# A change to a kernel

A Trainium2 kernel in raw Bass. Each change is traced through the code before it is run; then its result is given, and at the end why.

## The inputs

From the reference program:

~~~python
D_MODEL = 1024
BATCH = 1
SEQ = 256
DEPTH = 2
N_MIXERS = 2
N_MLA_LAYERS = (DEPTH + 1) // 2
N_SB_LAYERS = DEPTH // 2
BLOCK_Q = 128
EPS = 1e-6
MLA_HEADS = 8
MLA_Q_LORA = 384
MLA_KV_LORA = 256
MLA_NOPE = 128
MLA_ROPE = 64
MLA_V = 128
ROPE_THETA = 10000.0
POS_OFFSET_MAX = 4096
SB_HEADS = 8
SB_HEAD_DIM = D_MODEL // SB_HEADS
MEM_LEN = 256
MEM_HEADS = 4
MEM_HEAD_DIM = 128
D_FF = 4 * D_MODEL
NEG_BIG = -1e30
N_A_LAYERS = DEPTH // 2
N_B_LAYERS = DEPTH - N_A_LAYERS
ALPHA = (2.0 * DEPTH) ** 0.25
BETA = (8.0 * DEPTH) ** -0.25
LN_EPS = 1e-5
NEG_INF = -1e30
RET_HEADS = 4
RET_QK_DIM = D_MODEL // RET_HEADS
RET_V_DIM = 2 * D_MODEL // RET_HEADS
RET_CHUNK = 128
RET_IN = 2 * RET_HEADS * RET_QK_DIM + 2 * RET_HEADS * RET_V_DIM
NSA_HEADS = 16
NSA_GROUPS = 4
NSA_REP = NSA_HEADS // NSA_GROUPS
NSA_HEAD_DIM = D_MODEL // NSA_HEADS
N_BRANCH = 3
CMP_STRIDE = 16
CMP_LEN = 2 * CMP_STRIDE
CMP_HIDDEN = 256
SLC_BLOCK = 64
SLC_TOPK = 16
WINDOW = 512
Q_BLOCK = 128
def setup_inputs(seed=0):
    out = dict(first_inputs(seed))
    for name, value in second_inputs(seed + 1).items():
        if name != "x":
            out[name + "_2"] = value
    return out
def setup_inputs(seed=0):
    import zlib
    import numpy as np
    out = dict(_drawn_inputs(seed))
    spreads = {}
    factors = {'norm_mix': 3.725,
     'norm_cross': 8.0,
     'norm_mem': 7.554,
     'mla_g_q': 8.0,
     'mla_g_kv': 5.909,
     'ada_b_2': 3.32,
     'kv_ada_b_2': 29.213,
     'cmp_pe_2': 8.0,
     'cmp_b1_2': 62.566}
    for name, (base, spread) in spreads.items():
        noise = np.random.default_rng([zlib.crc32(name.encode()), seed]).standard_normal(out[name].shape)
        drawn = base * np.exp(spread * noise) if base else spread * noise
        out[name] = jnp.asarray(drawn.astype(out[name].dtype))
    for name, factor in factors.items():
        out[name] = (out[name] * factor).astype(out[name].dtype)
    return out
~~~

## The kernel

This version passes the check below. Parts that the changes do not touch are left out, as marked.

~~~python
import concourse.bass as bass
import numpy as np
from concourse import mybir
from contextlib import ExitStack
F32 = mybir.dt.float32
F32R = mybir.dt.float32r
I32 = mybir.dt.int32
U32 = mybir.dt.uint32
ALU = mybir.AluOpType
ACT = mybir.ActivationFunctionType
AX_X = mybir.AxisListType.X
P = 128
D = 1024
C = D // P
T = 256
TB = T // P
MEM = 256
D_FF = 4 * D
FF = D_FF // P
# ... lines 20 to 24 left out
NSA_H, NSA_G, NSA_D = 16, 4, 64
CMP_STRIDE, CMP_LEN, CMP_HID = 16, 32, 256
N_CMP = T // CMP_STRIDE - 1
PEER_H, N_KEYS, TOPK = 8, 128, 16
HC = PEER_H * 2
ROPE_THETA = 10000.0
EPS, LN_EPS = 1e-6, 1e-5
ALPHA = float((2.0 * DEPTH) ** 0.25)
MASKED = -1e30
LOWEST = -3.0e38
VECTOR_COLUMNS = [
    (0, "norm_mix"), (16, "norm_cross"), (32, "norm_mem"), (48, "norm_mlp"), (64, "norm_final"),
    (72, "mla_g_q"), (75, "mla_g_kv"), (128, "ln_g_2"), (160, "ln_b_2"), (192, "kv_ada_b_2"),
# ... lines 38 to 44 stand in the diff
    start, n = {}, 0
    for name, count in (("setup", 0), ("mla", 24), ("cross0", 6), ("mlp0", 16), ("sb", 12),
                        ("cross1", 6), ("mlp1", 16), ("retention", 24), ("groups", 12), ("route0", 18),
                        ("weigh0", T // 4), ("shared", 11), ("nsa", 5), ("route1", 18), ("weigh1", T // 4)):
        start[name] = n
        n += count
    return start
UNITS = first_units()
# ... lines 53 to 61 left out
PEER_TILES = [2 * 2 * FF + 16 + C + 32 + 2 * C + 16]
PEER_TILES.append(PEER_TILES[0] + 2 * P + 16)
def shape_constants():
    f = np.float32
    part = np.arange(P)
    eye = np.eye(P, dtype=f)
    iota = np.broadcast_to(np.arange(P, dtype=f), (P, P))
    q = part[:, None, None] + P * np.arange(TB)[None, :, None]
# ... lines 70 to 77 left out
    inv_col = inv_freq[(part % ROPE) % (ROPE // 2)][:, None]
    eps = np.stack([np.full(P, EPS, f), np.full(P, LN_EPS, f)], axis=1)
    keep = np.concatenate([eye, iota, np.ones((P, P), f), np.zeros((P, P), f), causal,
# ... lines 81 to 104 left out
class Count:
    def __init__(self):
        self.n = 0
    def up(self, k=1):
        self.n += k
        return self.n
def build(nc, I, out):
    with ExitStack() as ctx:
        def sb(name, shape, dt=F32):
            return ctx.enter_context(nc.sbuf_tensor(name, shape, dt))
        def sem(name):
            return ctx.enter_context(nc.semaphore(name))
        hT = sb("hT", [P, C, T])
        with ExitStack() as first_life:
            ring = first_life.enter_context(nc.sbuf_tensor("ring", [P, RING, PANEL], F32))
            xn = first_life.enter_context(nc.sbuf_tensor("xn", [P, C, T], F32))
            hot_rows = first_life.enter_context(nc.sbuf_tensor("hot_rows", [P, C, T], F32))
        tile_ring = sb("tile_ring", [P, RING, D])
        w_high = sb("w_high", [P, 2, D], F32R)
        w_low = sb("w_low", [P, 2, D], F32R)
        x_high = sb("x_high", [P, C, T], F32R)
        x_low = sb("x_low", [P, C, T], F32R)
        keep = sb("keep", [P, I["keep_const"].shape[1]])
        vecs = sb("vecs", [P, 3 * P])
        peT = sb("peT", [P, 2, CMP_LEN])
        mods = sb("mods", [P, MODS + 3 * C])
        shifts = mods[:, MODS:]
        cmp_w2 = sb("cmp_w2", [P, 2, 2, NSA_D])
        cmp_w2k = sb("cmp_w2k", [P, 2, 2, NSA_D])
        route = sb("route", [P, TB, 3, P])
# ... lines 135 to 141 stand in the diff
        ps = ctx.enter_context(nc.psum_tensor("ps", [P, 8, 512], F32))
        at = 0
        def const(n):
            nonlocal at
            at += n
            return keep[:, at - n:at]
        ident, iota, ones, zeros = const(P), const(P), const(P), const(P)
        causal = const(TB * T)
# ... lines 150 to 158 left out
        def region(start):
            pos = [start]
            def take(*dims):
                n = int(np.prod(dims))
                ap = arena[:, pos[0]:pos[0] + n]
                pos[0] += n
                assert pos[0] <= P * T
                if len(dims) == 2:
                    ap = ap.rearrange("p (a b) -> p a b", b=dims[1])
                if len(dims) == 3:
                    ap = ap.rearrange("p (a b c) -> p a b c", b=dims[1], c=dims[2])
                return ap
            take.pos = pos
            return take
# ... lines 173 to 223 left out
        score = [mem(HC, N_KEYS) for _ in range(TB)]
        comb = mem(PEER_H, TOPK * TOPK)
        equal = mem(PEER_H * TOPK, TOPK)
        top_v = mem(HC, TOPK)
        top_u = mem(HC, TOPK).bitcast(U32)
        top_i = mem(HC, TOPK)
        pick_v = mem(PEER_H, TOPK)
        pick_u = mem(PEER_H, TOPK).bitcast(U32)
        half_u = mem(2, PEER_H * TOPK).bitcast(U32)
        half_f = mem(2, PEER_H * TOPK)
        hot_row = hot_rows[:, :, :].rearrange("p a b -> p (a b)").rearrange("p (b t n) -> p b t n", b=2, n=P)
        hot_col = xn[:, :, :].rearrange("p a b -> p (a b)").rearrange("p (b t n) -> p b t n", b=2, n=P)
# ... lines 236 to 242 left out
        unit_done = sem("unit_done")
        unit_taken = sem("unit_taken")
        operand_ready = sem("operand_ready")
        dve_step = sem("dve_step")
        act_step = sem("act_step")
# ... lines 248 to 276 left out
        tile_used = sem("tile_used")
        keys_loaded = sem("keys_loaded")
        sums_open = sem("sums_open")
        high_ready = sem("high_ready")
        low_ready = sem("low_ready")
        row_high = sem("row_high")
        act_sums = sem("act_sums")
        gate_stored = sem("gate_stored")
# ... lines 285 to 292 stand in the diff
        def turned(b):
            return ps[:, (6, 3)[b % 2], :]
        def bank(u):
            return ps[:, u % BANKS, :]
        def bank2(u, n=T):
            return ps[:, u % BANKS, 0:2 * n].rearrange("p (a t) -> p a t", t=n)
        block = ctx.enter_context(nc.Block())
        @block.sync
        def _(sp):
            units = Count()
            bare = Count()
            issued = Count()
            freed = [None] * RING
            def panels(count, issue, free):
                n0 = issued.n
                issued.up(count)
                looped = count >= 2 * RING and count % RING == 0
                for i in range(RING if looped else count):
                    s = (n0 + i) % RING
# ... lines 312 to 315 left out
                if looped:
                    with sp.Fori(1, count // RING) as j:
                        for s in range(RING):
                            sp.wait_ge(*free((j - 1) * RING + s))
                            issue(j * RING + s, (n0 + s) % RING)
                    for i in range(count - RING, count):
                        freed[(n0 + i) % RING] = free(i)
            def by_unit(per_panel=1):
                u0 = units.n
                return lambda i: (unit_done, i * per_panel + (u0 + per_panel))
# ... lines 326 to 328 left out
            def columns(w, count, width=256, chunks=C):
                v = w.rearrange("(c p) n -> p c n", p=P)
                def issue(i, s):
                    sp.dma_start(ring[:, s, 0:chunks * width].rearrange("p (c n) -> p c n", n=width),
                                 v[:, :, bass.ds(i * width, width)]).then_inc(loaded[s], 16)
                panels(count, issue, by_unit())
                units.up(count)
            split, tile_freed = Count(), [None] * RING
# ... lines 337 to 342 left out
            def stream_tiles(count, issue, free=None):
                n0 = split.n
# ... lines 345 to 355 left out
            def row_tiles(w, count, free=None):
                v = w.rearrange("(i p) d -> i p d", p=P)
                stream_tiles(count, lambda i, s: sp.dma_start(tile_ring[:, s, :], v[i]).then_inc(tile_loaded[s], 16), free)
            def column_tiles(w, n_units, col=0):
                v = w.rearrange("(c p) n -> p c n", p=P)
                def issue(i, s):
                    sp.dma_start(tile_ring[:, s, :].rearrange("p (c n) -> p c n", n=P),
                                 v[:, :, bass.ds(i * P + col, P)]).then_inc(tile_loaded[s], 16)
# ... lines 364 to 426 left out
            def peer(l):
                column_tiles(I["peer_w_q_2"][l], 8)
                sp.wait_ge(unit_done, units.n - 7)
# ... lines 430 to 457 left out
            sp.wait_ge(unit_done, units.n - 7)
            sp.dma_start(b1_row, I["cmp_b1_2"].unsqueeze(0)).then_inc(b1_loaded, 16)
# ... lines 460 to 466 left out
            def issue_q(i, s):
                src = w_in[:, :, 512 * (i // 2):512 * (i // 2) + 512].rearrange("p c (e n) -> p c e n", e=2)
                dst = ring[:, s, :].rearrange("p (c r e d) -> p c r e d", r=2, e=2, d=NSA_D)
                for r in range(2):
                    for e in range(2):
                        col = P * (i % 2) + NSA_D * r
                        sp.dma_start(dst[:, :, r, e, :], src[:, :, e, col:col + NSA_D]).then_inc(loaded[s], 16)
# ... lines 474 to 494 left out
        def _(pool):
# ... lines 496 to 498 left out
                pool.dma_start(mod_tiles[:, s, :], v[i]).then_inc(mod_loaded[s], 16)
            for s in range(RING):
                load(s, s)
            with pool.Fori(1, MODS // RING) as j:
                for s in range(RING):
                    pool.wait_ge(mod_used, j * RING + (s + 1 - RING))
                    load(j * RING + s, s)
            pool.wait_ge(mod_used, MODS)
# ... lines 507 to 518 stand in the diff
            panels = Count()
            items, outs, hidden = Count(), Count(), Count()
            split = Count()
            def slot_ready(dmas=1):
                s = panels.n % RING
                panels.up()
                loads[s] += dmas
                pe.wait_ge(loaded[s], 16 * loads[s])
                return s
            def open_unit():
                u = units.n
                units.up()
                if u >= BANKS:
                    pe.wait_ge(unit_taken, u - BANKS + 1)
                return u
            def all_taken():
                pe.wait_ge(unit_taken, units.n)
            def wait_operand():
                pe.wait_ge(operand_ready, operands.up())
            def stream(count, body):
                if count >= 2 * RING and count % RING == 0:
                    s0, u0 = panels.n, units.n
                    with pe.Fori(0, count // RING) as j:
                        for k in range(RING):
                            s = (s0 + k) % RING
                            pe.wait_ge(loaded[s], j * 16 + 16 * (loads[s] + 1))
                            pe.wait_ge(unit_taken, j * RING + (u0 + k - BANKS + 1))
                            body(s, u0 + k).then_inc(unit_done, 1)
# ... lines 547 to 550 left out
                else:
                    for _ in range(count):
                        s = slot_ready()
                        u = open_unit()
                        body(s, u).then_inc(unit_done, 1)
            def feature_major(src, chunks=C):
# ... lines 557 to 587 left out
            def out_rows(count, src, dmas=1):
# ... lines 589 to 597 left out
                if count >= 2 * RING:
                    s0 = panels.n
# ... lines 600 to 614 left out
            def split_columns(count):
                n0, u0 = split.n, units.n
                with pe.Fori(0, count // BANKS) as j:
                    for k in range(2 * BANKS):
                        q, a = k // 2, k % 2
                        if a == 0:
                            pe.wait_ge(unit_taken, j * BANKS + (u0 + q - BANKS + 1))
                        pe.wait_ge(low_ready, j * (2 * BANKS) + (n0 + k + 1))
# ... lines 623 to 625 left out
                        mm.then_inc((tile_used, unit_done)[a], 1)
                split.up(2 * count)
                units.up(count)
            def split_rows(src, count):
                open_sums(src)
                n0 = split.n
                with pe.Fori(0, count // RING) as j:
                    for k in range(RING):
                        pe.wait_ge(low_ready, j * RING + (n0 + k + 1))
# ... lines 635 to 688 left out
            for i in range(3):
# ... lines 690 to 698 left out
                mm.then_inc(unit_done, 1)
            squares([range(QC), range(QC, QC + KVC)])
            wait_operand()
            for i in range(4):
# ... lines 703 to 709 left out
                mm.then_inc(unit_done, 1)
# ... lines 711 to 714 left out
                mm.then_inc(unit_done, 1)
            squares([range(C, 2 * C)])
            for i in range(2):
                s = slot_ready()
                w = ring[:, s, :].rearrange("p (c h n) -> p c h n", c=KVC, h=4)
                for pair in range(2):
# ... lines 721 to 725 left out
                    mm.then_inc(unit_done, 1)
                for b in range(TB):
# ... lines 728 to 731 left out
                    mm.then_inc(unit_done, 1)
# ... lines 733 to 735 left out
            nc.tensor.matmul(bank(u)[:, T:2 * T], rot_twice[0:ROPE, :], kpe[0:ROPE, :], start=True, stop=True).then_inc(unit_done, 1)
            for i in range(4):
                u = open_unit()
                nc.tensor.matmul(bank(u)[:, 0:T], rot, qpe[:, i, :], start=True, stop=True).then_inc(unit_done, 1)
# ... lines 740 to 752 left out
            def cross_and_mlp(l):
# ... lines 754 to 764 left out
                def weigh(h, pT, dst):
# ... lines 766 to 808 left out
            def peer(l):
# ... lines 810 to 813 left out
                for b in range(TB):
                    for i in range(4):
                        u = open_unit()
                        for k in range(4):
                            n = 4 * i + k
                            mm = nc.tensor.matmul(bank(u)[:, k * P:(k + 1) * P], pqT[:, n, b * P:(b + 1) * P],
                                                  keysT[:, n, :], start=True, stop=True)
                        mm.then_inc(unit_done, 1)
                all_taken()
                t0, n0 = l * P, split.n
                def tiles(j, begun=True):
                    for k in range(RING):
                        a = k % 2
                        pe.wait_ge(low_ready, j * RING + (n0 + k + 1))
                        if begun or k >= 2:
                            pe.wait_ge(gate_stored, j * RING + (t0 + k - 1))
                        for c in range(C):
                            mm = products(ps[:, 4 + a, 0:T], slice(c * P, (c + 1) * P), a, c, c == 0, c == C - 1)
                        mm.then_inc(act_sums, 1)
                tiles(0, begun=l > 0)
                with pe.Fori(1, P // RING) as j:
                    tiles(j)
                split.up(P)
                wait_operand()
                for b in range(TB):
                    u = open_unit()
                    for k in range(3):
                        mm = nc.tensor.transpose(bank(u)[:, k * P:(k + 1) * P], route[:, b, k, :], ident)
                    mm.then_inc(unit_done, 1)
                u0 = units.n
                assert u0 == UNITS[f"weigh{l}"]
# ... lines 845 to 851 stand in the diff
                            for t in range(4):
                                mm = nc.tensor.matmul(bank(u)[:, t * P:(t + 1) * P], hot_col[:, b, 4 * q + t, :],
                                                      hot_row[:, b, 4 * q + t, :], start=True, stop=True)
                            mm.then_inc(unit_done, 1)
                units.up(T // 4)
                all_taken()
                split_rows(gates, P)
            wait_operand()
# ... lines 860 to 863 left out
            for h in range(RET_H):
                u = open_unit()
                for kb in range(2):
                    for c in range(2):
                        n = 2 * h + c
                        mm = nc.tensor.matmul(bank(u)[:, kb * T:(kb + 1) * T - kb * P], KT[:, n, kb * P:(kb + 1) * P],
                                              QT[:, n, kb * P:T], start=c == 0, stop=c == 1)
                mm.then_inc(unit_done, 1)
                all_taken()
                for e2 in range(2):
                    u = open_unit()
                    for e in range(2):
                        col = h * RET_DV + (2 * e2 + e) * P
                        nc.tensor.matmul(bank(u)[:, e * T:(e + 1) * T], VR[:, 0, col:col + P], probT[:, 0, 0:T],
                                         start=True, stop=True)
                        mm = nc.tensor.matmul(bank(u)[:, e * T + P:(e + 1) * T], VR[:, 1, col:col + P], probT[:, 0, T:T + P],
                                              start=False, stop=True, skip_group_check=True)
                    mm.then_inc(unit_done, 1)
# ... lines 882 to 894 left out
            for c in range(2):
                for pair in range(2):
# ... lines 897 to 903 left out
                    mm.then_inc(unit_done, 1)
# ... lines 905 to 926 left out
            mm.then_inc(unit_done, 1)
# ... lines 928 to 932 left out
            mm.then_inc(unit_done, 1)
# ... lines 934 to 939 left out
            mm.then_inc(unit_done, 1)
            wait_operand()
            for i in range(4):
# ... lines 943 to 949 left out
                mm.then_inc(unit_done, 1)
# ... lines 951 to 973 left out
            def nsa_weigh(i, pT, dst):
# ... lines 975 to 979 left out
                cols = slice(g * NSA_D, (g + 1) * NSA_D)
# ... lines 981 to 990 left out
        def _(act):
            stats, items, steps, relus = Count(), Count(), Count(), Count()
            split, pairs, row_highs, opens = Count(), Count(), Count(), Count()
            A = nc.scalar.activation
# ... lines 995 to 999 left out
            def exponentials(n, width, causal_only):
                a0 = items.n
                for i in range(n + 2):
                    if i >= 2:
                        a, w = a0 + i - 2, width(i - 2)
                        act.wait_ge(probs_turned, a + 1)
                        dst, src = probT[:, a % 2, :], turned(a)
# ... lines 1007 to 1024 left out
            def cross_and_mlp(l, u0, rows0):
# ... lines 1026 to 1029 left out
                def relu_of(q, j, begun):
                    act.wait_ge(unit_done, j * BANKS + (u0 + q + 1))
                    if begun or q >= 2:
                        act.wait_ge(hidden_ready, j * BANKS + (r0 + q - 1))
                    A(relu[:, q % 2, :], ps[:, (u0 + q) % BANKS, :], ACT.Relu).then_inc(unit_taken, 1)
# ... lines 1035 to 1038 left out
            def high_columns(count, u0, tail=None):
                n0, p0 = split.n, pairs.n
                def high(k, j, begun=True):
                    act.wait_ge(tile_loaded[k % RING], j * 32 + 16 * (n0 // RING + k // RING + 1))
                    if begun or k >= 2:
                        if k % 2 == 0:
                            act.wait_ge(tile_used, j * BANKS + (p0 + k // 2))
                        else:
                            act.wait_ge(unit_done, j * BANKS + (u0 + k // 2))
                    A(w_high[:, k % 2, :], tile_ring[:, k % RING, :], ACT.Copy).then_inc(high_ready, 1)
# ... lines 1049 to 1057 left out
                n_it = count // BANKS
# ... lines 1059 to 1065 left out
            def high_rows(src, count, rows0):
                n0, r0 = split.n, row_highs.n
                act.wait_ge(sums_open, opens.up())
                def chunk(k, j):
                    A(x_high[:, k % RING, :], src[:, j * RING + k, :], ACT.Copy).then_inc(row_high, 1)
                def body(j, begun=True, ahead=True):
                    for k in range(RING):
                        act.wait_ge(tile_loaded[k], j * 16 + 16 * (n0 // RING + 1))
                        if begun or k >= 2:
                            act.wait_ge(panel_used, j * RING + (rows0 + k - 1))
                        A(w_high[:, k % 2, :], tile_ring[:, k, :], ACT.Copy).then_inc(high_ready, 1)
# ... lines 1077 to 1079 left out
                n_it = count // RING
# ... lines 1081 to 1088 left out
            A(c_wide, c_wide, ACT.Silu).then_inc(c_ready, 1)
            act.wait_ge(trig_asked, 1)
            A(cosT, trig[:, 0, :], ACT.Sin)
            A(sinT, trig[:, 1, :], ACT.Sin).then_inc(trig_ready, 1)
# ... lines 1093 to 1101 left out
            act.wait_ge(unit_done, UNITS["sb"] + 4)
            high_columns(8, UNITS["sb"] + 4)
            for i in range(SB_H + 1):
                if i < SB_H:
                    a = items.n + i
                    act.wait_ge(exp_asked, a + 1)
                    A(fail[:, a % 2, :], fail[:, a % 2, :], ACT.Exp).then_inc(act_step, 1)
                    act.wait_ge(act_step, steps.up())
                    A(fail[:, a % 2, :], fail[:, a % 2, :], ACT.Ln, bias=1.0).then_inc(exp_done, 1)
                if i >= 1:
                    a = items.n + i - 1
                    act.wait_ge(tail_ready, i)
                    A(prob[:, a % 3, :], prob[:, a % 3, :], ACT.Exp).then_inc(probs_ready, 1)
            items.up(SB_H)
            high_rows(oT, C, ROWS["sb"])
            cross_and_mlp(1, UNITS["mlp1"], ROWS["mlp1"])
            deviation([D], eps_rms)
            norms = Count()
            def layer_norm(m=None, high=False):
                n = norms.up() - 1
                for b in range(C // 2):
                    act.wait_ge(centered, n * C // 2 + b + 1)
                    pair = slice(2 * b, 2 * b + 2)
                    A(sq[:, pair, :], hT[:, pair, :], ACT.Square).then_inc(squared, 1)
# ... lines 1126 to 1128 left out
                for c in range(C):
                    act.wait_ge(normed, n * C + c + 1)
                    by = dict(bias=shifts[:, n * C + c:n * C + c + 1], scale=mods[:, m + 8 + c:m + 9 + c])
                    ins = A((whole_x if high else xn)[:, c, :], hT[:, c, :], ACT.Identity, **by)
                    if high:
                        ins = A(x_high[:, c, :], hT[:, c, :], ACT.Identity, **by)
                    ins.then_inc(modulated, 1)
            def peer(l):
                high_columns(8, UNITS[f"route{l}"])
# ... lines 1138 to 1143 stand in the diff
                        act.wait_ge(act_sums, j * BODY + (t0 + k - 1))
                    A(w_high[:, k % 2, :], tile_ring[:, k % RING, :], ACT.Copy).then_inc(high_ready, 1)
                def gelu(k, j):
                    act.wait_ge(act_sums, j * BODY + (t0 + k + 1))
                    A(gates[:, j * BODY + k, :], ps[:, 4 + k % 2, 0:T], ACT.Gelu_apprx_tanh).then_inc(gate_stored, 1)
                def tiles(j, ahead=True):
                    for k in range(BODY):
                        if k + 2 < BODY or ahead:
                            high(k + 2, j)
                        gelu(k, j)
                act.wait_ge(unit_done, UNITS[f"route{l}"] + 8)
# ... lines 1155 to 1183 stand in the diff
            high_columns(16, UNITS["retention"] + 8)
            act.wait_ge(unit_taken, UNITS["groups"])
            A(gT, gT, ACT.Silu).then_inc(silu_ready, 1)
            for h in range(RET_H):
                deviation([RET_DV], eps_ln)
            high_rows(oT, 2 * C, ROWS["retention"])
            layer_norm(24, high=True)
            peer(0)
            layer_norm(M_KV)
            for c in range(2):
                act.wait_ge(panel_used, ROWS["compression"] + 2 * (c + 1))
                A(hid_rows[:, c, :], ps[0:NSA_G * N_CMP, 4 + c, 0:CMP_HID], ACT.Gelu_apprx_tanh).then_inc(cmp_ready, 1)
            act.wait_ge(unit_taken, UNITS["route1"])
            A(gate, gate, ACT.Sigmoid).then_inc(silu_ready, 1)
# ... lines 1198 to 1203 left out
        def _(v):
            units, steps, means, items, outs = (Count() for _ in range(5))
            operands, silus, picks = (Count() for _ in range(3))
            stds, bare = Count(), Count()
            split, row_highs = Count(), Count()
            V = nc.vector
            def settle(k=1):
                v.wait_ge(dve_step, steps.up(k))
            def take(count, op, n=1):
                if count >= 2 * BANKS and count % BANKS == 0:
                    u0 = units.n
                    with v.Fori(0, count // BANKS) as j:
                        for k in range(BANKS):
                            v.wait_ge(unit_done, j * BANKS + (u0 + k + 1))
                            op(j * BANKS + k, u0 + k).then_inc(unit_taken, 1)
                    units.up(count)
                else:
                    for i in range(count):
                        v.wait_ge(unit_done, units.up())
                        op(i, units.n - 1).then_inc(unit_taken, 1)
# ... lines 1224 to 1227 left out
            def low_columns(count, op, done=unit_done, taken=unit_taken, looped=True, beside=None):
                n0, u0 = split.n, units.n
                def low(k, j):
                    v.wait_ge(high_ready, j * (2 * BANKS) + (n0 + k + 1))
                    V.tensor_tensor(w_low[:, k % 2, :], tile_ring[:, k % RING, :], w_high[:, k % 2, :].bitcast(F32),
                                    ALU.subtract).then_inc(low_ready, 1)
                def body(j, ahead=True):
                    for q in range(BANKS):
# ... lines 1236 to 1238 left out
                        v.wait_ge(done, j * BANKS + (u0 + q + 1))
                        op(j * BANKS + q, u0 + q if looped else u0 + j * BANKS + q).then_inc(taken, 1)
# ... lines 1241 to 1244 left out
                n_it = count // BANKS
# ... lines 1246 to 1254 left out
            def low_rows(src, count, beside=None):
                n0, r0 = split.n, row_highs.n
# ... lines 1257 to 1260 left out
                def body(j, ahead=True):
                    for k in range(RING):
                        v.wait_ge(high_ready, j * RING + (n0 + k + 1))
                        V.tensor_tensor(w_low[:, k % 2, :], tile_ring[:, k, :], w_high[:, k % 2, :].bitcast(F32),
                                        ALU.subtract).then_inc(low_ready, 1)
# ... lines 1266 to 1300 left out
            def soft_pre(i, scale, bias, w=T):
# ... lines 1302 to 1304 left out
                src = ps[:, 4 + a % 2, 0:TB * w]
                if bias is None:
                    V.tensor_scalar(p, src, scale, None, ALU.mult).then_inc(scores_taken, 1)
                else:
                    V.scalar_tensor_tensor(p, src, scale, bias, ALU.mult, ALU.add).then_inc(scores_taken, 1)
                v.wait_ge(scores_taken, a + 1)
                top = small[:, 16 + 2 * (a % 2):18 + 2 * (a % 2)]
                V.tensor_reduce(top, p.rearrange("p (b k) -> p b k", k=w), AX_X, ALU.max).then_inc(dve_step, 1)
                settle()
                V.tensor_scalar(small[:, 4 * (a % 2):4 * (a % 2) + 2], top, -1.0, None, ALU.mult).then_inc(exp_asked, 1)
            def soft_post(i, w=T, gates_of=None, one=None):
# ... lines 1316 to 1324 left out
                if gates_of is not None:
                    V.tensor_tensor(inv, inv, gates_of, ALU.mult).then_inc(dve_step, 1)
                    settle()
                V.tensor_tensor(p, p, inv.unsqueeze(2).broadcast_to([P, TB, w]), ALU.mult).then_inc(probs_ready, 1)
            def lift_turned(i):
                b = items.n + i
                v.wait_ge(probs_turned, b + 1)
                dst, src = probT[:, b % 2, :], turned(b)
                V.tensor_copy(dst[:, 0:T], src[:, 0:T])
                V.tensor_copy(dst[:, T + P:2 * T], src[:, T + P:2 * T]).then_inc(turned_taken, 1)
# ... lines 1335 to 1355 left out
            V.tensor_scalar(pos_f, pos_f, inv_col, None, ALU.mult).then_inc(dve_step, 1)
            settle()
            turns, wide = pe_tmp[:, 0:T], float(1.5 * 2 ** 23)
            V.tensor_scalar(turns, pos_f, float(1.0 / (2 * np.pi)), None, ALU.mult).then_inc(dve_step, 1)
            settle()
            V.tensor_scalar(turns, turns, wide, None, ALU.add).then_inc(dve_step, 1)
# ... lines 1362 to 1385 left out
            V.tensor_copy(lat[:, 4, :], ps[:, (units.n - 1) % BANKS, 0:T]).then_inc(unit_taken, 1)
            v.wait_ge(unit_taken, units.n)
# ... lines 1388 to 1408 left out
            for i in range(5):
                v.wait_ge(unit_done, units.up())
                z = bank(units.n - 1)
                if i == 0:
                    V.tensor_tensor(kpe, z[:, 0:T], cosT, ALU.mult).then_inc(dve_step, 1)
                    V.tensor_tensor(pe_tmp[:, 0:T], z[:, T:2 * T], sinT, ALU.mult).then_inc(unit_taken, 1)
                    dst = kpe
                else:
                    dst = qpe[:, i - 1, :]
                    V.tensor_tensor(dst, dst, cosT, ALU.mult).then_inc(dve_step, 1)
                    V.tensor_tensor(pe_tmp[:, 0:T], z[:, 0:T], sinT, ALU.mult).then_inc(unit_taken, 1)
                settle()
                v.wait_ge(unit_taken, units.n)
# ... lines 1422 to 1429 left out
            def modulation(a):
                m0 = made.n
                each = a * RING
                def beside(k, j):
                    for i in range(a):
# ... lines 1435 to 1437 left out
                        V.scalar_tensor_tensor(z, z, 1.0, c_wide, ALU.mult, ALU.mult,
                                               accum_out=mods[:, bass.ds(m, 1)]).then_inc(mod_used, 1)
                return beside
            def modulations():
                v.wait_ge(mod_used, MODS)
                V.tensor_tensor(mods[:, 0:M_KV], mods[:, 0:M_KV], vecs[:, V_ADAB:V_ADAB + M_KV], ALU.add).then_inc(dve_step, 1)
                V.tensor_tensor(mods[:, M_KV:MODS], mods[:, M_KV:MODS], vecs[:, V_KVB:V_KVB + 16], ALU.add).then_inc(dve_step, 1)
# ... lines 1445 to 1458 left out
            def cross_and_mlp(l):
# ... lines 1460 to 1471 left out
                u0 = units.n
# ... lines 1473 to 1493 left out
            def sb_pre(i):
# ... lines 1495 to 1497 left out
                V.scalar_tensor_tensor(p, ps[:, 4 + a % 2, :], float(HD ** -0.5), strict,
                                       ALU.mult, ALU.add).then_inc(scores_taken, 1)
                v.wait_ge(scores_taken, a + 1)
                V.scalar_tensor_tensor(fail[:, a % 2, :], p, -1.0, p, ALU.mult, ALU.min).then_inc(exp_asked, 1)
            def sb_post(i):
# ... lines 1503 to 1505 left out
                V.scalar_tensor_tensor(f, p, 0.0, f, ALU.max, ALU.add).then_inc(dve_step, 1)
# ... lines 1507 to 1512 left out
                V.tensor_tensor(p, p, cum, ALU.add).then_inc(tail_ready, 1)
# ... lines 1514 to 1520 left out
            def modulate(m, dst=xn):
                for c in range(C):
                    ins = V.tensor_scalar(dst[:, c, :], hT[:, c, :], mods[:, m + 8 + c:m + 9 + c], mods[:, m + c:m + c + 1],
                                          ALU.mult, ALU.add)
                return ins
            def layer_norm(g, n, panels, high=False):
                V.tensor_scalar(hT[:, :, :], hT[:, :, :], ALPHA, None, ALU.mult).then_inc(dve_step, 1)
                settle()
                v.wait_ge(panel_used, bare.up(panels))
                for b in BANK_ORDER:
                    for c in (2 * b, 2 * b + 1):
                        ins = V.scalar_tensor_tensor(hT[:, c, :], ps[:, 4 + b, (c % 2) * T:(c % 2 + 1) * T],
                                                     mods[:, g + c:g + c + 1], hT[:, c, :], ALU.mult, ALU.add)
# ... lines 1534 to 1536 left out
                V.tensor_scalar(rstd[:, T:2 * T], ps[:, 7, 0:T], 1.0 / D, None, ALU.mult).then_inc(dve_step, 1)
                settle()
                mean = rstd[:, T:2 * T].unsqueeze(1).broadcast_to([P, 2, T])
                for b in range(C // 2):
                    pair = hT[:, 2 * b:2 * b + 2, :]
                    V.tensor_tensor(pair, pair, mean, ALU.subtract).then_inc(centered, 1)
# ... lines 1543 to 1545 left out
                for c in range(C):
                    V.scalar_tensor_tensor(hT[:, c, :], hT[:, c, :], vecs[:, V_LNG + 8 * n + c:V_LNG + 8 * n + c + 1],
                                           rstd[:, 0:T], ALU.mult, ALU.mult).then_inc(normed, 1)
                if n < 3:
                    for c in range(C):
                        v.wait_ge(modulated, n * C + c + 1)
                        if high:
                            ins = V.tensor_tensor(x_low[:, c, :], whole_x[:, c, :], x_high[:, c, :].bitcast(F32), ALU.subtract)
                    if high:
                        operand(ins)
                v.wait_ge(normed, n * C + C)
                for c in range(C):
                    ins = V.tensor_scalar(hT[:, c, :], hT[:, c, :], vecs[:, V_LNB + 8 * n + c:V_LNB + 8 * n + c + 1],
                                          None, ALU.add)
                    if n == 3 and c % 4 == 3:
                        ins.then_inc(out_ready, 1)
# ... lines 1562 to 1620 stand in the diff
                V.tensor_reduce(total, w, AX_X, ALU.add).then_inc(dve_step, 1)
# ... lines 1622 to 1641 stand in the diff
                def rows_ahead(j, b):
                    v.wait_ge(unit_done, j * 4 + (u0 + 2 * b - 2))
                    rows_of(b, j * 16 + b * 8)
                def weight(j, b):
                    for q in range(2):
                        u = u0 + 2 * b + q
                        v.wait_ge(unit_done, j * 4 + (u + 1))
                        g = gates[:, :, bass.ds(j * 16 + (8 * b + 4 * q), 4)]
                        V.tensor_tensor(g, ps[:, u % BANKS, :].rearrange("p (t i) -> p i t", i=P), g,
                                        ALU.mult).then_inc(unit_taken, 1)
                rows_ahead(0, 0)
                with v.Fori(0, T // 16 - 1) as j:
# ... lines 1654 to 1662 left out
                split.up(P)
# ... lines 1664 to 1668 left out
            def rotated_or_gate(i, u):
# ... lines 1670 to 1672 left out
                wide = [t.unsqueeze(1).broadcast_to([P, 2, T]) for t in (ret_cos, ret_sin)]
                cs, sn = ret_t[:, 0, :], ret_t[:, 1, :]
                v.wait_ge(unit_taken, u)
                V.tensor_tensor(cs.rearrange("p (a t) -> p a t", t=T), z, wide[0], ALU.mult).then_inc(dve_step, 1)
                V.tensor_tensor(sn.rearrange("p (a t) -> p a t", t=T), z, wide[1], ALU.mult).then_inc(dve_step, 1)
# ... lines 1678 to 1685 left out
            v.wait_ge(unit_taken, units.n)
            for h in range(RET_H):
                own = oT[:, 4 * h:4 * h + 4, :]
# ... lines 1689 to 1696 left out
                V.tensor_tensor(own, own, rstd[:, (h % 2) * T:(h % 2 + 1) * T].unsqueeze(1).broadcast_to([P, 4, T]),
                                ALU.subtract).then_inc(dve_step, 1)
# ... lines 1699 to 1701 left out
            for h in range(RET_H):
                own = oT[:, 4 * h:4 * h + 4, :]
# ... lines 1704 to 1708 left out
                V.tensor_tensor(own, own, rstd[:, 0:T].unsqueeze(1).broadcast_to([P, 4, T]), ALU.mult).then_inc(dve_step, 1)
# ... lines 1710 to 1726 left out
            v.wait_ge(unit_taken, units.n)
            v.wait_ge(pe_loaded, 64)
            for c in range(2):
                for g in range(NSA_G):
                    for odd in range(2):
                        half = slice(odd * NSA_D, (odd + 1) * NSA_D)
                        mine = g // 2 * 2 + (g % 2 ^ odd)
                        for part in range(2):
                            at = part * CMP_STRIDE
                            src = raw[half, c, mine, at:at + N_CMP * CMP_STRIDE].rearrange("p (n l e) -> p e l n", e=2, l=CMP_STRIDE // 2)
# ... lines 1737 to 1750 left out
            scale = float(NSA_D ** -0.5)
# ... lines 1752 to 1803 left out
~~~

## The check

Each version is built for the chip and then run in the instruction-level simulator with its race detector on. The run must end, and the outputs must be finite and agree with the reference within bounds. A version can fail by a data race, a semaphore race, a deadlock, NaN or inf, wrong values, a read of memory that it has not written, or a refusal by the build. The simulator fills memory that was never written with NaN and refuses most reads of bytes that still belong to an earlier tile.

## Change 1, to the kernel above

~~~diff
--- before.py
+++ after.py
@@ -38,7 +38,6 @@
     (256, "ada_b_2"),
 ]
 RING = 4
-ACT_ROWS = 7
 PANEL = 2048
 BANKS = 4
 def first_units():
@@ -135,7 +134,6 @@
         spare = sb("spare", [P, 4 * T])
         slots = spare[:, 0:3 * T].rearrange("p (k t) -> p k t", t=T)
         spread = sb("spread", [P, 4 * T])
-        minus = spread[:, 0:3 * T].rearrange("p (k t) -> p k t", t=T)
         std, rstd = spread[:, 0:2 * T], spread[:, 2 * T:4 * T]
         small = sb("small", [P, 64])
         arena = sb("arena", [P, P * T])
@@ -285,8 +283,8 @@
         routed = sem("routed")
         pick_exp = sem("pick_exp")
         row_hot = sem("row_hot")
-        row_diff = sem("row_diff")
-        act_row_hot = sem("act_row_hot")
+        col_diff = sem("col_diff")
+        col_hot = sem("col_hot")
         out_ready = sem("out_ready")
         stored = sem("stored")
         BANK_ORDER = (3, 0, 1, 2)
@@ -507,12 +505,14 @@
             pool.dma_start(ret_const, I["ret_const"]).then_inc(ret_loaded, 16)
             pool.wait_ge(const_loaded, 32)
             for l in range(DEPTH):
-                n0 = PEER_TILES[l]
-                with pool.Fori(0, P // RING) as j:
-                    for k in range(RING):
-                        pool.wait_ge(high_ready, j * RING + (n0 + k + 1))
-                        nc.gpsimd.tensor_tensor(w_low[:, k % 2, :], tile_ring[:, k, :], w_high[:, k % 2, :].bitcast(F32),
-                                                ALU.subtract).then_inc(low_ready, 1)
+                u0 = UNITS[f"weigh{l}"]
+                pool.wait_ge(unit_taken, u0)
+                wide = iota.unsqueeze(1).broadcast_to([P, 8, P])
+                with pool.Fori(0, T // 16) as j:
+                    for b in range(2):
+                        pool.wait_ge(unit_done, j * 4 + (u0 + 2 * b - 2))
+                        cols = slots[:, 1, bass.ds(j * 16 + b * 8, 8)].unsqueeze(2).broadcast_to([P, 8, P])
+                        nc.gpsimd.tensor_tensor(hot_col[:, b, :, :], wide, cols, ALU.subtract).then_inc(col_diff, 1)
         @block.tensor
         def _(pe):
             units, operands, loads = Count(), Count(), [0] * RING
@@ -845,7 +845,7 @@
                 with pe.Fori(0, T // 16) as j:
                     for b in range(2):
                         pe.wait_ge(row_hot, j * 2 + (l * T // 8 + b + 1))
-                        pe.wait_ge(act_row_hot, j * 2 + (l * T // 8 + b + 1))
+                        pe.wait_ge(col_hot, j * 2 + (l * T // 8 + b + 1))
                         for q in range(2):
                             u = u0 + 2 * b + q
                             pe.wait_ge(unit_taken, j * 4 + (u - BANKS + 1))
@@ -1138,6 +1138,7 @@
                 t0, n0 = l * P, split.n
                 BODY = 2 * RING
                 n_it = P // BODY
+                free_tiles = (P * T // 2 + HC * T + HC * N_KEYS) // (BODY * T)
                 def high(k, j, begun=True):
                     act.wait_ge(tile_loaded[k % RING], j * 32 + 16 * (n0 // RING + k // RING + 1))
                     if begun or k >= 2:
@@ -1155,29 +1156,21 @@
                 for k in range(2):
                     high(k, 0, begun=False)
                 tiles(0)
-                with act.Fori(1, n_it // 2) as j:
+                with act.Fori(1, free_tiles) as j:
                     tiles(j)
                 act.wait_ge(routed, l + 1)
-                with act.Fori(n_it // 2, n_it - 1) as j:
+                A(route[:, :, 2, :], route[:, :, 2, :], ACT.Exp).then_inc(pick_exp, 1)
+                with act.Fori(free_tiles, n_it - 1) as j:
                     tiles(j)
                 tiles(n_it - 1, ahead=False)
-                A(route[:, :, 2, :], route[:, :, 2, :], ACT.Exp).then_inc(pick_exp, 1)
-                u0 = UNITS[f"weigh{l}"]
-                act.wait_ge(unit_taken, u0)
-                def half_rows(j, b):
-                    d0 = l * T // 8 + b
-                    act.wait_ge(unit_done, j * 4 + (u0 + 2 * b - 2))
-                    for k in range(8 - ACT_ROWS, 8):
-                        ins = A(hot_row[:, b, k, :], iota, ACT.Abs, bias=minus[:, 0, bass.ds(j * 16 + (8 * b + k), 1)])
-                    ins.then_inc(row_diff, 1)
-                    act.wait_ge(row_diff, j * 2 + (d0 + 1))
-                    for k in range(8 - ACT_ROWS, 8):
-                        t = bass.ds(j * 16 + (8 * b + k), 1)
-                        ins = A(hot_row[:, b, k, :], hot_row[:, b, k, :], ACT.Relu, bias=slots[:, 2, t], scale=minus[:, 2, t])
-                    ins.then_inc(act_row_hot, 1)
+                s0 = steps.n
                 with act.Fori(0, T // 16) as j:
                     for b in range(2):
-                        half_rows(j, b)
+                        act.wait_ge(col_diff, j * 2 + (l * T // 8 + b + 1))
+                        A(hot_col[:, b, :, :], hot_col[:, b, :, :], ACT.Abs).then_inc(act_step, 1)
+                        act.wait_ge(act_step, j * 2 + (s0 + b + 1))
+                        A(hot_col[:, b, :, :], hot_col[:, b, :, :], ACT.Relu, bias=1.0, scale=-1.0).then_inc(col_hot, 1)
+                steps.up(T // 8)
                 split.up(P)
                 high_rows(gates, P, ROWS[f"experts{l}"])
             act.wait_ge(unit_done, UNITS["retention"] + 8)
@@ -1562,59 +1555,93 @@
                 return ins
             def peer(l):
                 low_columns(8, copy_pair(pqT))
+                n0, tiles = split.n, Count()
+                def low(k, j=0):
+                    v.wait_ge(high_ready, j * RING + (n0 + k + 1))
+                    V.tensor_tensor(w_low[:, k % 2, :], tile_ring[:, k % RING, :], w_high[:, k % 2, :].bitcast(F32),
+                                    ALU.subtract).then_inc(low_ready, 1)
+                def tile():
+                    low(tiles.up() - 1)
+                def tile_every(few, r):
+                    if r % few == few - 1:
+                        tile()
+                for _ in range(2):
+                    tile()
                 for b in range(TB):
                     take(4, lambda i, u: V.tensor_copy(score[b][:, 4 * i:4 * i + 4, :], bank(u).rearrange("p (k n) -> p k n", n=P)))
                 v.wait_ge(unit_taken, units.n)
-                def top16(src, value, index, n):
+                def top16(src, value, index, n, few):
                     for half in range(2):
                         lot = slice(8 * half, 8 * half + 8)
                         for r in range(n):
                             ins = V.max(value[:, r, lot], src[:, r, :])
-                        ins.then_inc(dve_step, 1)
+                            if r == n - 1:
+                                ins.then_inc(dve_step, 1)
+                            tile_every(few, r)
                         settle()
                         for r in range(n):
                             ins = V.max_index(index[:, r, lot], value[:, r, lot], src[:, r, :])
-                        ins.then_inc(dve_step, 1)
+                            if r == n - 1:
+                                ins.then_inc(dve_step, 1)
+                            tile_every(few, r)
                         settle()
                         if half == 0:
                             for r in range(n):
                                 ins = V.match_replace(src[:, r, :], value[:, r, lot], src[:, r, :], LOWEST)
-                            ins.then_inc(dve_step, 1)
+                                if r == n - 1:
+                                    ins.then_inc(dve_step, 1)
+                                tile_every(few, r)
                             settle()
                 for b in range(TB):
-                    top16(score[b], top_v, top_u, HC)
+                    top16(score[b], top_v, top_u, HC, 4)
                     V.tensor_copy(top_i, top_u)
                     pairs = top_v.rearrange("p (h c) k -> p h c k", c=2)
-                    V.tensor_tensor(comb.rearrange("p h (a b) -> p h a b", b=TOPK),
-                                    pairs[:, :, 0, :].unsqueeze(3).broadcast_to([P, PEER_H, TOPK, TOPK]),
-                                    pairs[:, :, 1, :].unsqueeze(2).broadcast_to([P, PEER_H, TOPK, TOPK]),
-                                    ALU.add).then_inc(dve_step, 1)
-                    settle()
-                    top16(comb, pick_v, pick_u, PEER_H)
+                    for part in range(2):
+                        hs = slice(PEER_H // 2 * part, PEER_H // 2 * (part + 1))
+                        V.tensor_tensor(comb[:, hs, :].rearrange("p h (a b) -> p h a b", b=TOPK),
+                                        pairs[:, hs, 0, :].unsqueeze(3).broadcast_to([P, PEER_H // 2, TOPK, TOPK]),
+                                        pairs[:, hs, 1, :].unsqueeze(2).broadcast_to([P, PEER_H // 2, TOPK, TOPK]),
+                                        ALU.add).then_inc(dve_step, 1)
+                        tile()
+                    settle(2)
+                    top16(comb, pick_v, pick_u, PEER_H, 3)
                     flat = pick_u.rearrange("p h k -> p (h k)")
                     V.tensor_scalar(half_u[:, 0, :], flat, 4, None, ALU.logical_shift_right)
                     V.tensor_scalar(half_u[:, 1, :], flat, 15, None, ALU.bitwise_and).then_inc(dve_step, 1)
                     settle()
                     V.tensor_copy(half_f, half_u).then_inc(dve_step, 1)
+                    tile()
                     settle()
                     for c in range(2):
-                        V.tensor_tensor(equal, iota[:, 0:TOPK].unsqueeze(1).broadcast_to([P, PEER_H * TOPK, TOPK]),
-                                        half_f[:, c, :].unsqueeze(2).broadcast_to([P, PEER_H * TOPK, TOPK]),
-                                        ALU.is_equal).then_inc(dve_step, 1)
-                        settle()
-                        e4 = equal.rearrange("p (h k) a -> p h k a", k=TOPK)
                         idx = top_i.rearrange("p (h c) k -> p h c k", c=2)[:, :, c, :]
-                        V.tensor_tensor(e4, e4, idx.unsqueeze(2).broadcast_to([P, PEER_H, TOPK, TOPK]),
-                                        ALU.mult).then_inc(dve_step, 1)
-                        settle()
-                        V.tensor_reduce(route[:, b, c, :], equal, AX_X, ALU.add).then_inc(dve_step, 1)
-                        settle()
+                        for part in range(2):
+                            hs = slice(PEER_H // 2 * part, PEER_H // 2 * (part + 1))
+                            own = equal[:, P // 2 * part:P // 2 * (part + 1), :]
+                            V.tensor_tensor(own, iota[:, 0:TOPK].unsqueeze(1).broadcast_to([P, P // 2, TOPK]),
+                                            half_f[:, c, P // 2 * part:P // 2 * (part + 1)].unsqueeze(2).broadcast_to([P, P // 2, TOPK]),
+                                            ALU.is_equal).then_inc(dve_step, 1)
+                            tile()
+                            settle()
+                            e4 = own.rearrange("p (h k) a -> p h k a", k=TOPK)
+                            V.tensor_tensor(e4, e4, idx[:, hs, :].unsqueeze(2).broadcast_to([P, PEER_H // 2, TOPK, TOPK]),
+                                            ALU.mult).then_inc(dve_step, 1)
+                            tile()
+                            settle()
+                            V.tensor_reduce(route[:, b, c, P // 2 * part:P // 2 * (part + 1)], own, AX_X, ALU.add).then_inc(dve_step, 1)
+                            tile()
+                            settle()
                     ins = V.tensor_tensor(route[:, b, 2, :].rearrange("p (h k) -> p h k", k=TOPK), pick_v,
                                           pick_v[:, :, 0:1].broadcast_to([P, PEER_H, TOPK]), ALU.subtract)
                     if b == 0:
                         ins.then_inc(dve_step, 1)
                         settle()
                 ins.then_inc(routed, 1)
+                assert tiles.n < P - RING
+                while tiles.n % RING:
+                    tile()
+                with v.Fori(tiles.n // RING, P // RING - 1) as j:
+                    for k in range(RING):
+                        low(k, j)
                 v.wait_ge(pick_exp, picks.up())
                 w = route[:, :, 2, :].rearrange("p b (h k) -> p b h k", k=TOPK)
                 total = small[:, 44:60].rearrange("p (b h) -> p b h", h=PEER_H)
@@ -1622,20 +1649,15 @@
                 settle()
                 V.reciprocal(small[:, 44:60], small[:, 44:60]).then_inc(dve_step, 1)
                 settle()
+                for k in range(RING):
+                    low(P - RING + k)
                 operand(V.tensor_tensor(w, w, total.unsqueeze(3).broadcast_to([P, TB, PEER_H, TOPK]), ALU.mult))
-                def lift_slots(i, u):
-                    z = bank(u)[:, 0:3 * P].rearrange("p (k t) -> p k t", t=P)
-                    V.tensor_scalar(minus[:, :, i * P:(i + 1) * P], z, -1.0, None, ALU.mult).then_inc(dve_step, 1)
-                    settle()
-                    return V.tensor_copy(slots[:, :, i * P:(i + 1) * P], z)
-                take(2, lift_slots)
+                take(2, lambda i, u: V.tensor_copy(slots[:, :, i * P:(i + 1) * P],
+                                                   bank(u)[:, 0:3 * P].rearrange("p (k t) -> p k t", t=P)))
                 v.wait_ge(unit_taken, units.n)
                 u0 = units.n
-                wide = iota.unsqueeze(1).broadcast_to([P, 8, P])
                 def rows_of(b, t):
-                    cols = slots[:, 1, bass.ds(t, 8)].unsqueeze(2).broadcast_to([P, 8, P])
-                    V.tensor_tensor(hot_col[:, b, :, :], wide, cols, ALU.is_equal)
-                    for k in range(8 - ACT_ROWS):
+                    for k in range(8):
                         ins = V.tensor_scalar(hot_row[:, b, k, :], iota, slots[:, 0, bass.ds(t + k, 1)],
                                               slots[:, 2, bass.ds(t + k, 1)], ALU.is_equal, ALU.mult)
                     ins.then_inc(row_hot, 1)
~~~

### Trace

1. The hunks, in order.
 - `ACT_ROWS` and the `minus` view of `spread` go.
 - Semaphores `row_diff`, `act_row_hot` become `col_diff`, `col_hot`.
 - Pool: the loop making `w_low` (`high_ready` in, `low_ready` out) is replaced by differences written into `hot_col`.
 - PE: the wait `act_row_hot` becomes `col_hot`.
 - ACT: `free_tiles` replaces `n_it // 2` as the point of `act.wait_ge(routed, l + 1)`; the Exp moves up; `half_rows` becomes Abs and Relu on `hot_col`.
 - DVE `peer`: the low parts of the 128 expert tiles are interleaved into routing; `comb` and `equal` are made in halves.
 - DVE: `lift_slots` and `hot_col` go; all 8 rows of `hot_row` are made there.

2. Names. `ACT_ROWS`, `minus`, `row_diff` and `act_row_hot` each lose their printed uses along with their definitions. `col_diff` rises once per half on Pool, two per trip of 16 trips, T//8 = 32 per layer. ACT's wait `j * 2 + (l * T // 8 + b + 1)` runs 1, 2, ..., 32 for l = 0, then from 33. `col_hot` has the same count at PE. Counts close.

3. Pool operands. `hot_col`, `iota` and `slots` are SBUF, so the bar on GpSimd touching PSUM does not apply. `pool.wait_ge(unit_taken, u0)` places the first read of `slots` after `take(2, ...)`, whose copies raise `unit_taken` to u0. For reuse of half b, `unit_done >= j*4 + u0 + 2b - 2`: at j = 1, b = 0 this is u0 + 2, which covers both units of half 0 in trip 0. At j = 0 it is u0 - 2 or u0, already met. Closes.

4. ACT's Abs then Relu on `hot_col`: `act_step` is waited between them at `j * 2 + (s0 + b + 1)`, and `steps.up(T // 8)` adds 32. The value is 1 - |iota - col| clipped at 0: one at the match, zero elsewhere, for integer columns. Correct in value.

5. DVE sequence numbers. `low(k, j)` waits `high_ready` at `j * RING + (n0 + k + 1)`, with n0 = `split.n` after `low_columns(8, ...)`. The removed Pool loop used `PEER_TILES[l]` for the same absolute count, and `split.up(P)` still stands afterwards. PE's `low_ready` wait has the same form. `low` is now the only printed maker of these increments in this phase.

6. Buffer reuse of `w_low[:, k % 2]`: is tile k-2 consumed first? ACT's `high(k)` waits `act_sums` for tile k-2, and `low(k)` waits `high(k)`. Tiles 0 and 1 follow `act.wait_ge(unit_done, UNITS[f"route{l}"] + 8)`, after all column units. `w_high` is safe likewise: `act_sums` of k-2 follows PE's wait on `low_ready` of k-2. Closes.

7. Tiles DVE makes before `routed`, counted by hand.
 - Before the scores: 2.
 - `top16(score[b], ..., HC, 4)`: n = 16, r = 3, 7, 11, 15 give 4 per loop. Loops: max, max_index, match_replace for half 0, max, max_index for half 1, five in all: 20.
 - `comb` halves: 2.
 - `top16(comb, ..., PEER_H, 3)`: n = 8, r = 2 and 5 give 2 per loop, five loops: 10.
 - After `half_f`: 1.
 - `equal`: 2 values of c, 2 parts, 3 tiles: 12.
 Per b: 20 + 2 + 10 + 1 + 12 = 45. Two b: 90. With the first 2: 92, so indices 0 to 91. All come before `ins.then_inc(routed, 1)`. The assert 92 < 124 holds; 92 % 4 = 0, so the `while` adds none; the `Fori(23, 31)` does 92 to 123, and the last four are 124 to 127. The total of 128 is right.

8. High parts ACT makes before waiting for `routed`. BODY = 8, n_it = 16. free_tiles = (128*256//2 + 16*256 + 16*128) // (8*256) = (16384 + 4096 + 2048) // 2048 = 22528 // 2048 = 11.
 - Two by `high(k, 0, begun=False)`: tiles 0, 1.
 - `tiles(0)`: `high(k + 2, 0)` for k = 0..7: tiles 2 to 9.
 - `act.Fori(1, 11)`: j = 1..10. A middle trip j = 5 makes 42 to 49; the last, j = 10, makes 82 to 89.
 Is the end exclusive? `act.Fori(free_tiles, n_it - 1)` is followed by `tiles(n_it - 1, ahead=False)`, so it is. Highs made: 2 + 88 = 90, indices 0 to 89. `high_ready` stands at n0 + 90.

9. Do 92 and 90 meet? The last three tiles before `routed` belong to b = 1, c = 1, part = 1. Indices 89, 90 and 91 follow the `is_equal`, the multiply and the reduce of that part. `low(89)` waits n0 + 90 and goes. `low(90)` waits n0 + 91. ACT's next high is tile 90, made by `high(2, 11)` in `tiles(11)`, which lies behind `act.wait_ge(routed, l + 1)`. For l = 0 that wants `routed` = 1, whose increment sits on DVE's `ins` after `low(91)`. DVE waits for ACT, ACT for DVE.

10. Could anything else free either side? `high_ready` increments printed are all on ACT, and Pool's loop now makes neither `high_ready` nor `low_ready`. `routed` is raised at one place only. The ordering of streams is fixed: DVE runs its queue in order, and a wait on it holds back what follows, so the subtract for `route[:, 1, 2, :]` cannot pass. The left-out lines of `low_columns` could shift n0, but n0 is the absolute count that Pool's removed loop also needed, and a smaller n0 would pair `low` with earlier tiles.

11. Could a race come earlier? ACT stores `gates` for tiles 0 to 87 before the wait, bytes to 88*256 = 22528 words, which by the formula reach the end of `keysT`. Tiles 80 to 87 overlay `keysT`. `gelu(80)` needs `low(80)`, made in b = 1, well past PE's score matmuls, which read `keysT`; the chain `low_ready`, `act_sums`, orders it. The query overlay from tile 64 comes after PE's score matmuls on the same queue, again through `act_sums`. The layout lines of `mem` are left out; the formula is the evidence. No earlier fault shows.

12. `settle(2)` after the two `comb` halves matches two increments, and each `top16` loop raises `dve_step` once at r = n - 1, matching one `settle()`. No stray count.

13. Forecast. The one fault found is certain on every schedule: DVE needs 92 high parts before it announces `routed`, while ACT supplies 90 before it waits for `routed`. The first `peer(0)` stops there, ahead of the Pool columns and the expert sums.

Verdict before the run: it deadlocks (chance of passing: 4 in 100).

### Result

The version deadlocked.

~~~text
DeadlockException: Deadlock detected!
simulate(): machine quiescent with 10 timeline(s) still parked — deadlock:
  Core 0: DVE waits for ACT, ACT waits for DVE.
  The program has branches, so an instruction said to be still to come may never run.
  Core 0: DVE is stuck at I-10951 (TensorTensor, kernel.py:1561): high_ready (Sem153) is 306 and must be >= 307. ACT I-7407 (Activation, kernel.py:1146) would add 1, but comes 6 instructions after I-7391, where ACT is stuck; 85 more instructions would add to it.
  Core 0: ACT is stuck at I-7391 (Activation, kernel.py:1162): routed (Sem158) is 0 and must be >= 1. DVE I-10957 (TensorTensor, kernel.py:1633) would add 1, but comes 3 instructions after I-10951, where DVE is stuck; 1 more instruction would add to it.
  Core 0: PE is stuck at I-4365 (RegisterAlu, just before kernel.py:612): low_ready (Sem154) is 306 and must be >= 307. DVE I-10951 (TensorTensor, kernel.py:1561) would add 1, but DVE is stuck at it; 141 more instructions would add to it.
  Core 0: PL is stuck at I-1176 (RegisterMove, just after kernel.py:505): unit_taken (Sem111) is 132 and must be >= 134. DVE I-10998 (TensorCopy, kernel.py:1655) would
~~~

## Trying a fix

Step 9 of the trace found this: `high_ready` 306 is n0 + 90, 307 is `low(90)`, and ACT sits at `routed`. Dropping the `tile()` after `tensor_reduce` leaves 84 tiles before `routed`, without moving ACT's gate-storage limit.

~~~diff
--- before.py
+++ after.py
@@ -1629,5 +1629,4 @@
                             settle()
                             V.tensor_reduce(route[:, b, c, P // 2 * part:P // 2 * (part + 1)], own, AX_X, ALU.add).then_inc(dve_step, 1)
-                            tile()
                             settle()
                     ins = V.tensor_tensor(route[:, b, 2, :].rearrange("p (h k) -> p h k", k=TOPK), pick_v,
~~~

Each b now makes 41 tiles, so 2 + 82 = 84 low parts precede `routed`, below ACT's 90 high parts. `Fori(21, 31)` makes 84 to 123 and the last four close at 128, in both layers. ACT's gelu up to tile 87 can finish once DVE passes `routed`. The `settle()` counts stay. The risk left is a fault in the new Pool and ACT column path, which the deadlock hid. Chance of passing: 85 in 100.

The patched version passed the check.

The run confirms that the cycle is gone and that the Pool and ACT column path behind it finishes without a reported race; the patched version was not run on a chip. The patch cures the fault. It gives up eight interleaved low parts per layer, four in each `b`, which `Fori(21, 31)` now makes after `routed`. The margin is 90 high parts against 84, so the patch drops more than the cycle required: 90 low parts before `routed` would also have been within ACT's supply. The printed assert on `tiles.n` does not guard this limit.

## Why change 1 failed

The rule comes from the code: each engine runs its queue in order, so DVE may need before `routed` no more high parts than ACT makes before waiting for it. Before the change Pool made the low parts on its own queue, and DVE's routing held no wait on `high_ready`. A chip would hang too (not run): the Trainium skill's debugging page lists unsatisfiable semaphore waits as a cause of hangs.

The trace in hindsight. The forecast of a deadlock was right. Steps 7 to 9 decided it, and both of their totals hold on a recount.

Step 10 leaned on left-out lines of `low_columns` for n0; `PEER_TILES[0]` is 216, and 216 + 90 = 306 matches the message and settles that doubt. Step 11 rests on the left-out `mem` layout and the `free_tiles` formula. The deadlock message does not confirm the layout. The patched version keeps those overlays, though `gelu(84)` to `gelu(87)` now wait for low parts that DVE makes after `routed`, and it ran without a reported race.

To carry over. When one engine's in-order stream gains work paced by another engine that itself pauses for a signal from the first, count the items each side needs and supplies before that signal: here 92 against 90.
